# A change to a kernel

A Trainium2 kernel in raw Bass. Each change is traced through the code before it is run; then its result is given, and at the end why.

## The inputs

From the reference program:

~~~python
D_MODEL = 1024
BATCH = 1
SEQ = 256
DEPTH = 2
D_MIX = D_MODEL
GLA_HEADS = 4
GLA_DV = D_MIX // 2 // GLA_HEADS
GLA_DK = GLA_DV // 2
GLA_RANK = 16
GLA_GATE_NORM = 16.0
HG_HEADS = 4
HG_DK = 128
HG_DV = D_MIX // 2 // HG_HEADS
CHUNK = 64
D_FF_DENSE = 2816
N_EXPERTS = 8
TOP_K = 2
D_FF_EXPERT = 3584
PLE_DIM = 256
EPS = 1e-6
HEAD_EPS = 1e-5
F_MIN = 1e-6
GLA_QK = GLA_HEADS * GLA_DK
GLA_V = GLA_HEADS * GLA_DV
HG_K = HG_HEADS * HG_DK
HG_V = HG_HEADS * HG_DV
IN_SPLIT_SIZES = (GLA_QK, GLA_QK, GLA_V, GLA_V, GLA_RANK, GLA_RANK,
                  HG_K, HG_K, HG_K, HG_V, HG_V)
D_IN_PROJ = sum(IN_SPLIT_SIZES)
kernel_name = "hybrid_gla_hgrn2_moe_bidir_encoder"
_drawn_inputs = setup_inputs
def setup_inputs(seed: int = 0) -> dict:
    key = jax.random.key(seed)
    ks = jax.random.split(key, 24)
    f32 = jnp.float32
    def nrm(k, shape, fan_in):
        return jax.random.normal(k, shape, f32) * (fan_in ** -0.5)
    def gain(k, shape):
        return 1.0 + 0.05 * jax.random.normal(k, shape, f32)
    n_dense = (DEPTH + 1) // 2
    n_moe = DEPTH // 2
    return {
        "x": jax.random.normal(ks[0], (BATCH, SEQ, D_MODEL), f32),
        "p": jax.random.normal(ks[1], (DEPTH, BATCH, SEQ, PLE_DIM), f32),
        "w_in": nrm(ks[2], (DEPTH, D_MODEL, D_IN_PROJ), D_MODEL),
        "gla_wg2": nrm(ks[3], (DEPTH, 2, GLA_RANK, GLA_QK), GLA_RANK),
        "gla_bg": 0.1 * jax.random.normal(ks[4], (DEPTH, 2, GLA_QK), f32),
        "hg_lb_logits": jax.random.normal(ks[5], (DEPTH, 2, HG_K), f32),
        "gla_onorm": gain(ks[6], (DEPTH, GLA_DV)),
        "hg_onorm": gain(ks[7], (DEPTH, HG_DV)),
        "w_out": nrm(ks[8], (DEPTH, D_MIX, D_MODEL), D_MIX),
        "norm_mix": gain(ks[9], (DEPTH, D_MODEL)),
        "norm_ffn": gain(ks[10], (DEPTH, D_MODEL)),
        "w_dense_gate": nrm(ks[11], (n_dense, D_MODEL, D_FF_DENSE), D_MODEL),
        "w_dense_up": nrm(ks[12], (n_dense, D_MODEL, D_FF_DENSE), D_MODEL),
        "w_dense_down": nrm(ks[13], (n_dense, D_FF_DENSE, D_MODEL), D_FF_DENSE),
        "w_router": nrm(ks[14], (n_moe, D_MODEL, N_EXPERTS), D_MODEL),
        "w_exp_gate": nrm(ks[15], (n_moe, N_EXPERTS, D_MODEL, D_FF_EXPERT), D_MODEL),
        "w_exp_up": nrm(ks[16], (n_moe, N_EXPERTS, D_MODEL, D_FF_EXPERT), D_MODEL),
        "w_exp_down": nrm(ks[17], (n_moe, N_EXPERTS, D_FF_EXPERT, D_MODEL), D_FF_EXPERT),
        "w_ple_proj": nrm(ks[18], (DEPTH, PLE_DIM, D_MODEL), PLE_DIM),
        "w_ple_gate": nrm(ks[19], (DEPTH, D_MODEL, D_MODEL), D_MODEL),
        "norm_ple": gain(ks[20], (DEPTH, D_MODEL)),
        "norm_final": gain(ks[21], (D_MODEL,)),
    }
def setup_inputs(seed=0):
    import zlib
    import numpy as np
    out = dict(_drawn_inputs(seed))
    spreads = {}
    factors = {}
    for name, (base, spread) in spreads.items():
        noise = np.random.default_rng([zlib.crc32(name.encode()), seed]).standard_normal(out[name].shape)
        drawn = base * np.exp(spread * noise) if base else spread * noise
        out[name] = __import__('jax').numpy.asarray(drawn.astype(out[name].dtype))
    for name, factor in factors.items():
        out[name] = (out[name] * factor).astype(out[name].dtype)
    return out
~~~

## The kernel

This version passes the check below. Parts that the changes do not touch are left out, as marked.

~~~python
from contextlib import ExitStack
import concourse.bass as bass
import numpy as np
from concourse import mybir
F32 = mybir.dt.float32
BF16 = mybir.dt.bfloat16
F32R = mybir.dt.float32r
I32 = mybir.dt.int32
U32 = mybir.dt.uint32
ACT = mybir.ActivationFunctionType
ALU = mybir.AluOpType
P = 128
D = 1024
T = 256
NT = T // P
KD = D // P
DEPTH = 2
EPS, HEAD_EPS, F_MIN = 1e-6, 1e-5, 1e-6
LN_F_MIN = -13.815510557964274
CHUNK = 64
# ... lines 21 to 24 left out
FG = 256
RING = 6
SLOT = 2048
SPLIT_RING = 3
SUB = 8
SUB_SCALE = 2.0 ** -14
LEVELS = (8, 16, 32)
# ... lines 32 to 39 left out
O_MASK = 0
# ... lines 41 to 44 left out
O_RST = O_ONE + P
NCONST = O_RST + T
HEADS = [[(u, 64 * hh, 64, 2 * u + hh) for hh in range(2)] for u in range(2)] + \
        [[(u, 0, P, 4 + u - 2)] for u in range(2, 6)]
PAIRS = [[(hd, t) for hd in heads for t in range(NT)] for heads in HEADS]
GROUPS_OF = [2 * len(p) for p in PAIRS]
NGROUP = sum(GROUPS_OF)
GROUP0 = [sum(GROUPS_OF[:u]) for u in range(6)]
# ... lines 53 to 69 left out
    for L in range(DEPTH):
# ... lines 71 to 84 left out
    for n, (name, engine) in enumerate(order):
# ... lines 86 to 88 left out
def trunk_kernel(nc, x, p, w_in, gla_wg2, gla_bg, hg_lb_logits, gla_onorm, hg_onorm, w_out, norm_mix,
# ... lines 90 to 92 left out
    with ctx:
        def sb(name, shape, dt=F32):
            return ctx.enter_context(nc.sbuf_tensor(name, shape, dt))
        def sem(name):
            return ctx.enter_context(nc.semaphore(name))
        def shared(first, second):
            places = []
            for tiles in (first, second):
                with ExitStack() as scope:
                    places.append([scope.enter_context(nc.sbuf_tensor(name, shape, dt)) for name, shape, dt in tiles])
            size = max(sum(4 * int(np.prod(shape[1:])) for _, shape, _ in tiles) for tiles in (first, second))
            ctx.enter_context(nc.sbuf_tensor("place_of_" + first[0][0], [P, size // 4], F32))
            return places
# ... lines 106 to 116 stand in the diff
            [("SG", [P, 2, 512], F32), ("HS", [P, 2, 512], F32), ("HH", [P, 2, 512], F32R),
             ("HL", [P, 2, 512], F32R), ("VH", [P, KD, CAP], F32R), ("VL", [P, KD, CAP], F32R),
             ("YH", [P, D], F32R), ("YL", [P, D], F32R), ("PICK", [P, NT, CAP], F32), ("PICKT", [P, T], F32R)])
        NF = G[:, 0, 0:4, :].rearrange("p a b -> p (a b)")
        CST = sb("CST", [P, NCONST])
        RV = sb("RV", [NROW, P])
        RC = sb("RC", [P, NROW])
        LB = sb("LB", [P, 4, 8])
        LBX = sb("LBX", [P, 6, 8])
        TOT = sb("TOT", [P, 2, 6, 4])
        EF = sb("EF", [P, 2, 6, 4])
        WG2 = sb("WG2", [2 * RANK, DEPTH, 2, T])
        GLT = sb("GLT", [2 * RANK, T])
        PIN = sb("PIN", [P, DEPTH, NT, PLE])
        PH = sb("PH", [P, 2, T], F32R)
        PL = sb("PL", [P, 2, T], F32R)
# ... lines 133 to 136 left out
        HST = sb("HST", [P, 3, 16])
        ZB = sb("ZB", [1, 512], BF16)
        RT = sb("RT", [P, 24, 16])
# ... lines 140 to 145 left out
        psum = [ctx.enter_context(nc.psum_tensor(f"bank{i}", [P, 512], F32)) for i in range(8)]
# ... lines 147 to 152 left out
        reset = CST[:, O_RST:O_RST + T]
# ... lines 154 to 156 left out
        high_ready = sem("high_ready")
        split_ready = sem("split_ready")
# ... lines 159 to 162 left out
        slot_full = [sem(f"slot_full{i}") for i in range(RING)]
# ... lines 164 to 174 left out
        forget_ready = sem("forget_ready")
        logf_ready = sem("logf_ready")
        softplus_step = sem("softplus_step")
        sums_ready = sem("sums_ready")
        edge_ready = sem("edge_ready")
        diff_ready = sem("diff_ready")
        exp_ready = sem("exp_ready")
        diag_ready = sem("diag_ready")
        decayed_ready = sem("decayed_ready")
        score_full = sem("score_full")
        masked = sem("masked")
        summed = sem("summed")
        av_done = sem("av_done")
        osq = sem("head_squares")
# ... lines 189 to 224 left out
        assert ND % 2 == 1 and NG % 2 == 0 and (3 * NG) % RING == 0
        UNITS = []
        for L in range(DEPTH):
            UNITS += [("in", L, part, piece) for part, piece, form, _ in PROJ if form != "decay"]
# ... lines 229 to 233 left out
                UNITS += [("dd", ND - 1), ("pp", L)] + [("pg", L, n) for n in range(4)]
        U0 = {u: n for n, u in enumerate(UNITS)}
        UE = len(UNITS)
        TAIL = [("pp", 1)] + [("pg", 1, n) for n in range(4)]
        NSMALL = 9 + 3 * DEPTH
# ... lines 239 to 250 stand in the diff
            sp.dma_start(h[:, :, :], x[0].rearrange("(t p) d -> p t d", p=P)).then_inc(x_in, 16)
            small = [
                (CST[:, :], consts),
                (RV[C_MIX:C_MIX + 16, :], norm_mix.rearrange("l (k p) -> (l k) p", p=P)),
                (RV[C_FFN:C_FFN + 16, :], norm_ffn.rearrange("l (k p) -> (l k) p", p=P)),
# ... lines 256 to 270 left out
            def load(n, src, further=0):
                if not isinstance(further, int) or n + further >= RING:
                    sp.wait_ge(split_ready, further + n - RING + 1)
                dst = ring[:, n % RING, :].rearrange("p (k n) -> p k n", k=src.shape[1])
                sp.dma_start(dst, src).then_inc(slot_full[n % RING], 16)
# ... lines 276 to 325 left out
            sp.dma_start(out[0].rearrange("(t p) d -> p t d", p=P), hn[:, :, :]).then_inc(out_done, 16)
# ... lines 327 to 336 left out
        def data(eng, name):
            _, engine, n = number[name]
            eng.wait_ge(emptied[engine], n)
        @block.tensor
        def _(pe):
            mm = nc.tensor.matmul
            def split(n, further=0):
                pe.wait_ge(split_ready, n + 1 + further)
# ... lines 345 to 378 left out
            nc.tensor.transpose(psum[7][:, 0:NROW], RV[:, :], ident[0:NROW, 0:NROW]).then_inc(filled, 1)
# ... lines 380 to 400 left out
            def scan(L):
                data(pe, ("hfb", 1, L))
                data(pe, ("hv", 1, L))
                waiting = []
                def scores(g, ins):
                    n = L * NGROUP + g
# ... lines 407 to 409 left out
                    for keys, k_ap, q_ap in ins:
                        last = mm(psum[4 + n % 4][keys, c * P:(c + 1) * P], k_ap, q_ap, start=True, stop=True)
                        c += keys.stop == P
                    last.then_inc(score_full, 1)
                def weighted(g, sources, head, t, first, final):
                    n = L * NGROUP + g
                    if g % 2:
                        pe.wait_ge(masked, n + 1)
                    else:
# ... lines 419 to 445 stand in the diff
                            if len(waiting) > 2:
                                weighted(*waiting.pop(0))
                for w in waiting:
                    weighted(*w)
            def mix_out(L):
                pe.wait_ge(y_ready, L + 1)
                turn_tokens(("yT", L), 4)
                for n in range(4):
                    tokens(psum[n], cols(split(U0[("out", L, n)])), (XH, XL)).then_inc(filled, 1)
            def dense():
                for n in range(4):
                    data(pe, ("mix", 0, n))
                for b in range(4):
                    mm(psum[b][:, :], ZB[0:1, 0:P], ZB[0:1, :], start=True, stop=False, skip_group_check=True)
                first = U0[("dg", 0)]
                def gate_up(half, n, further, free):
                    for c in range(2):
                        if free is not None:
                            pe.wait_ge((silu_ready, hs_ready)[c], free)
                        columns(psum[4 + c + 2 * half], cols(split(n + c, further))).then_inc(gu_full[c], 1)
# ... lines 466 to 486 left out
            def route():
# ... lines 488 to 503 left out
                mm(bank[:, 16:24], ones, m[:, 8:16], start=False, stop=True).then_inc(filled, 1)
# ... lines 505 to 512 left out
            def job(j):
# ... lines 514 to 519 left out
                def gate_or_up(f, half, which, n, on, wait):
# ... lines 521 to 527 left out
                def turn(f, half, wait):
# ... lines 529 to 544 left out
                def step(f, half, n, on, wait, turn_wait=True, first=False):
                    gate_or_up(f, half, 0, n, on, wait)
                    turn(f - 1, 1 - half, turn_wait)
                    gate_or_up(f, half, 1, n + 1, on, wait)
# ... lines 549 to 555 left out
                step(1, 1, UE + 2, further, False, turn_wait=False, first=True)
                step(2, 0, UE + 5, further, True, turn_wait=False)
# ... lines 558 to 568 left out
                for t in range(NT):
                    for c in range(2):
                        bank, place = psum[4 + 2 * t + c][:, :], PICKT[:, t * P:(t + 1) * P]
                        mm(bank, place, YH[:, c * 512:(c + 1) * 512], start=True, stop=False)
                        mm(bank, place, YL[:, c * 512:(c + 1) * 512], start=False, stop=True).then_inc(scat_full, 1)
            def ple(L, base, further):
# ... lines 575 to 579 left out
                for n in range(4):
                    tokens(psum[n], w, (PH, PL), 2, slice(n * FG, (n + 1) * FG)).then_inc(filled, 1)
                for n in range(4):
                    tokens(psum[4 + n], cols(split(base + 1 + n, further)), (XH, XL)).then_inc(filled, 1)
            for L in range(DEPTH):
# ... lines 585 to 589 left out
                if L == 0:
                    dense()
                    ple(0, U0[("pp", 0)], 0)
# ... lines 593 to 600 left out
        def both_ways(t, offset, m, step):
            return part_of(t, offset, [[step + m, 2], [2 * m, T // (2 * m)], [1, m]])
        @block.scalar
        def _(act):
            fn = nc.scalar.activation
            def take(name, bank):
                act.wait_ge(filled, number[name][0])
# ... lines 608 to 614 stand in the diff
            def scaled_high(name, first_bank, column):
                for b in range(4):
                    bank = take(name + (b,), first_bank + b)
                    for c in range(2):
                        col = column(2 * b + c)
                        last = fn(XH[:, 2 * b + c, :], bank[:, c * T:(c + 1) * T], ACT.Copy, scale=RC[:, col:col + 1])
                    last.then_inc(xh_ready, 1)
            for n in range(SPLIT_RING):
                high(n)
            act.wait_ge(lb_shifted, 1)
            fn(LBX[:, 3:5, :], LBX[:, 1:3, :], ACT.Exp).then_inc(lb_exp, 1)
            fn(WRH[:, :, :], WR[:, :, :], ACT.Copy).then_inc(router_high, 1)
            def norm(r):
                if r == 0:
                    act.wait_ge(x_in, 16)
                else:
                    act.wait_ge(h_ready, r)
                for t in range(NT):
                    fn(hn[:, t, :], h[:, t, :], ACT.Square, accum_out=STAT[:, 0, r, t:t + 1]).then_inc(squares, 1)
# ... lines 634 to 645 stand in the diff
                    if engine == "a":
                        bank = take((part, piece, L), PROJ_BANK[part, piece])
                        two = bank[:, :].rearrange("p (a n) -> p a n", a=2)
                        if form == "tok":
                            c = piece * FG + (512 if part == "hr" else 0)
                            fn(SR[:, :, c:c + FG], two, ACT.Silu).then_inc(emptied["a"], 1)
                        elif part == "hq":
                            fn(Q[:, 2 + 2 * piece:4 + 2 * piece, :], two, ACT.Silu).then_inc(emptied["a"], 1)
                        else:
                            d, u = (0 if part == "hff" else 1), 2 + 2 * piece
                            fn(G[:, d, u:u + 2, :], two, ACT.Sigmoid)
# ... lines 657 to 692 stand in the diff
                high(last_unit + 2)
                scaled_high(("yT", L), 4, lambda k: (C_GON if k < 4 else C_HON) + L)
                high(last_unit + 3)
                for n in range(4):
                    follow(("out", L, n))
            def dense():
                first = U0[("dg", 0)]
                def step(f, half, turns, wait):
                    n = first + 3 * (f if isinstance(f, int) else 2 - half) + 2
# ... lines 702 to 704 left out
                    fn(SG[:, half, :], psum[4 + 2 * half][:, :], ACT.Silu).then_inc(silu_ready, 1)
# ... lines 706 to 714 left out
                    fn(HH[:, half, :], HS[:, half, :], ACT.Copy).then_inc(hh_ready, 1)
# ... lines 716 to 726 left out
            def gather_high(j):
                for b in range(2):
                    act.wait_ge(gather_full, 2 * j + b + 1)
                    for k in range(4 * b, 4 * b + 4):
                        c = C_FFN + KD + k
                        last = fn(VH[:, k, :], psum[2 + b][:, (k % 4) * P:(k % 4 + 1) * P], ACT.Copy,
                                  scale=RC[:, c:c + 1])
                    last.then_inc(vh_ready, 1)
            def job(j):
                base, jt = NG * j, 3 * NG // RING * j
                def silu(f, half, wait):
# ... lines 738 to 740 left out
                    fn(SG[:, half, 0:FG], psum[4 + 2 * half][:, 0:FG], ACT.Silu).then_inc(e_silu, 1)
                def turned(f, half, wait):
# ... lines 743 to 745 left out
                    fn(HH[:, half, 0:FG], psum[2 + half][:, 0:FG], ACT.Copy).then_inc(e_hh, 1)
                def step(f, half, n, turns, wait, turned_wait):
                    silu(f, half, wait)
                    turned(f - 1, 1 - half, turned_wait)
# ... lines 750 to 755 left out
                fn(PICKT[:, :], psum[2][:, 0:T], ACT.Copy).then_inc(pickT_ready, 1)
# ... lines 757 to 774 left out
                for c in range(2):
                    fn(YH[:, c * 512:(c + 1) * 512], psum[c][:, :], ACT.Copy).then_inc(yh_ready, 1)
                gather_high(j + 1)
                high(UE + 3 * NG + 2, jt)
            def ple(L, base, turns):
                fn(PH[:, :, :], take(("pT", L), 7)[:, :].rearrange("p (a n) -> p a n", a=2),
                   ACT.Copy).then_inc(xh_ready, 1)
# ... lines 782 to 784 left out
                for n in range(4):
# ... lines 786 to 788 left out
                    fn(SG[:, n % 2, :], bank[:, :], ACT.Sigmoid).then_inc(emptied["a"], 1)
                    if L == 0 or n < 1:
                        high(base + SPLIT_RING + 1 + n, turns)
            for L in range(DEPTH):
# ... lines 793 to 800 left out
                else:
                    for t in range(NT):
                        act.wait_ge(rt_shift, t + 1)
                        fn(RT[:, 2, t * 8:(t + 1) * 8], RT[:, 1, t * 8:(t + 1) * 8], ACT.Exp,
                           accum_out=RT[:, 3, t:t + 1]).then_inc(rt_exp, 1)
# ... lines 806 to 810 left out
                    further = 3 * NG // RING * nj
                norm(3 * L + 2)
                ple(L, U0[("pp", 0)] if L == 0 else UE, further)
            norm(6)
        @block.gpsimd
# ... lines 816 to 841 stand in the diff
            tt, ts, stt = nc.vector.tensor_tensor, nc.vector.tensor_scalar, nc.vector.scalar_tensor_tensor
            steps = [0]
            def link(ins):
                steps[0] += 1
                ins.then_inc(dve_step, 1)
                dve.wait_ge(dve_step, steps[0])
            def take(name, bank):
                dve.wait_ge(filled, number[name][0])
                return psum[bank]
# ... lines 851 to 857 stand in the diff
            nc.vector.memset(JC[:, :, :], 0.0)
            link(nc.vector.memset(EF[:, :, :, :], 1.0))
            for n in range(SPLIT_RING):
                low(n)
            nc.vector.tensor_copy(RC[:, :], take("rows", 7)[:, 0:NROW]).then_inc(emptied["v"], 1)
            data(dve, "rows")
            l0, l1 = RC[:, C_LB:C_LB + 8], RC[:, C_LB + 8:C_LB + 16]
            link(tt(LBX[:, 0, :], l0, l1, ALU.max))
            tt(LBX[:, 1, :], l0, LBX[:, 0, :], ALU.subtract)
            tt(LBX[:, 2, :], l1, LBX[:, 0, :], ALU.subtract).then_inc(lb_shifted, 1)
            dve.wait_ge(lb_exp, 1)
            link(tt(LBX[:, 5, :], LBX[:, 3, :], LBX[:, 4, :], ALU.add))
            link(nc.vector.reciprocal(LBX[:, 0, :], LBX[:, 5, :]))
            tt(LBX[:, 1, :], LBX[:, 3, :], LBX[:, 0, :], ALU.mult)
            link(tt(LBX[:, 2, :], LBX[:, 4, :], LBX[:, 0, :], ALU.mult))
# ... lines 873 to 877 left out
            tt(WRL[:, :, :], WR[:, :, :], WRH[:, :, :].bitcast(F32), ALU.subtract).then_inc(router_ready, 1)
            def scaled_low(name, first_bank, column, high_count):
                for b in range(4):
                    dve.wait_ge(xh_ready, high_count + b + 1)
                    bank = take(name + (b,), first_bank + b)
                    for c in range(2):
                        col = column(2 * b + c)
                        last = stt(XL[:, 2 * b + c, :], bank[:, c * T:(c + 1) * T], RC[:, col:col + 1],
                                   XH[:, 2 * b + c, :].bitcast(F32), ALU.mult, ALU.subtract)
                    last.then_inc(emptied["v"], 1)
            def norm(r, col):
                dve.wait_ge(squares, 2 * r + 2)
                ts(STAT[:, 1, r, :], STAT[:, 0, r, :], 1.0 / D, EPS, ALU.mult, ALU.add).then_inc(mean_ready, 1)
                dve.wait_ge(root_ready, r + 1)
                link(nc.vector.reciprocal(STAT[:, 0, r, :], STAT[:, 2, r, :]))
                for t in range(NT):
                    last = ts(hn[:, t, :], h[:, t, :], STAT[:, 0, r, t:t + 1], None, ALU.mult)
                if col is None:
                    link(last)
                    dve.wait_ge(last_in, 16)
                    tt(hn[:, :, :], hn[:, :, :], NF[:, :].unsqueeze(1).to_broadcast([P, NT, D]),
                       ALU.mult).then_inc(h_ready, 1)
                    return
# ... lines 901 to 906 stand in the diff
                        two = bank[:, :].rearrange("p (a n) -> p a n", a=2)
                    if part == "glr":
                        nc.vector.tensor_copy(GLT[:, :], bank[0:2 * RANK, 0:T]).then_inc(emptied["v"], 1)
                    elif part == "gq":
                        ts(Q[:, 0:2, :], two, float(P // 2) ** -0.5, None, ALU.mult).then_inc(emptied["v"], 1)
                    elif part == "gk":
                        nc.vector.tensor_copy(K[:, 0, 0:2, :], two)
                        nc.vector.tensor_copy(K[:, 1, 0:2, :], two).then_inc(emptied["v"], 1)
                    elif part == "z":
                        for u in range(2):
                            c = C_BG + 4 * L + 2 * piece + u
                            last = ts(G[:, piece, u, :], bank[:, u * T:(u + 1) * T], RC[:, c:c + 1], None, ALU.add)
                        last.then_inc(emptied["v"], 1)
                    elif part in ("gv", "hv"):
                        c = (0 if part == "gv" else 512) + piece * FG
                        nc.vector.tensor_copy(V[:, :, c:c + FG], two).then_inc(emptied["v"], 1)
                    if form != "decay" and U0[("in", L, part, piece)] + SPLIT_RING <= last_unit:
                        low(U0[("in", L, part, piece)] + SPLIT_RING)
                    if part == "gq":
                        data(dve, ("hq", 1, L))
                        ts(Q[:, 2:6, :], Q[:, 2:6, :], float(P) ** -0.5, None, ALU.mult)
                        data(dve, ("hfb", 1, L))
                        for d in range(2):
                            for u in range(4):
                                c = 4 * d + u
                                ts(K[:, d, 2 + u, :], K[:, d, 2 + u, :], LB[:, 2 + L, c:c + 1], None, ALU.mult)
                                last = ts(G[:, d, 2 + u, :], G[:, d, 2 + u, :], LB[:, 2 + L, c:c + 1],
# ... lines 934 to 1008 stand in the diff
                link(nc.vector.reciprocal(HST[:, 0, :], HST[:, 2, :]))
                for g in range(2):
                    for t in range(NT):
                        for hd in range(4):
                            n, c = 8 * g + 4 * t + hd, 512 * g + hd * P
                            last = stt(hn[:, t, c:c + P], psum[2 * g + t][:, hd * P:(hd + 1) * P],
                                       HST[:, 0, n:n + 1], SR[:, t, c:c + P], ALU.mult, ALU.mult)
                last.then_inc(y_ready, 1)
                low(last_unit + 1)
                low(last_unit + 2)
                scaled_low(("yT", L), 4, lambda k: (C_GON if k < 4 else C_HON) + L, 17 * L + 4)
                low(last_unit + 3)
                for n in range(4):
                    two = take(("mix", L, n), n)[:, :].rearrange("p (a n) -> p a n", a=2)
                    hv = h[:, :, n * FG:(n + 1) * FG]
                    tt(hv, two, hv, ALU.add).then_inc(emptied["v"], 1)
                    low(U0[("out", L, n)] + SPLIT_RING)
                data(dve, ("mix", L, 3))
                nc.vector.memset(LBX[:, 0, 0:1], 0.0).then_inc(h_ready, 1)
            def dense():
                first = U0[("dg", 0)]
                def step(f, half, further):
                    static = isinstance(f, int)
                    n = first + 3 * (f if static else 2 - half) + 2
# ... lines 1033 to 1038 left out
                    tt(HS[:, half, :], psum[5 + 2 * half][:, :], SG[:, half, :], ALU.mult).then_inc(hs_ready, 1)
                    low(first + 4 if static and f == 0 else n + 1, further)
                    dve.wait_ge(hh_ready, f + 1)
                    tt(HL[:, half, :], HS[:, half, :], HH[:, half, :].bitcast(F32), ALU.subtract).then_inc(hidden_ready, 1)
# ... lines 1043 to 1052 left out
                for t in range(NT):
                    for c in range(2):
                        hv = h[:, t, c * 512:(c + 1) * 512]
                        last = tt(hv, psum[2 * t + c][:, :], hv, ALU.add)
                last.then_inc(h_ready, 1)
            def route():
# ... lines 1059 to 1061 left out
                for t in range(NT):
                    w = slice(8 * t, 8 * t + 8)
                    link(nc.vector.max(RT[:, 5, w], lg[:, w]))
                    ts(sh[:, w], lg[:, w], RT[:, 5, 8 * t:8 * t + 1], None, ALU.subtract).then_inc(rt_shift, 1)
# ... lines 1066 to 1082 left out
                tt(picks, RT[:, 9, :], RT[:, 10, :], ALU.add).then_inc(rt_mask, 1)
# ... lines 1084 to 1110 left out
            def picks(j):
# ... lines 1112 to 1114 left out
                for t in range(NT):
                    ts(PICK[:, t, :], iota, PLACE[:, t:t + 1], None, ALU.is_equal).then_inc(pick_ready, 1)
# ... lines 1117 to 1124 left out
            def job(j):
# ... lines 1126 to 1129 left out
                def hidden(f, half, wait):
# ... lines 1131 to 1134 left out
                    tt(HS[:, half, 0:FG], psum[5 + 2 * half][:, 0:FG], SG[:, half, 0:FG], ALU.mult).then_inc(e_hid, 1)
                def turned(f, half):
                    dve.wait_ge(e_hh, base + f + 1)
                    tt(HL[:, half, 0:FG], psum[2 + half][:, 0:FG], HH[:, half, 0:FG].bitcast(F32),
                       ALU.subtract).then_inc(e_ht, 1)
                def step(f, half, n, on, wait):
                    turned(f - 1, 1 - half)
                    low(UE + n, on)
                    hidden(f, half, wait)
# ... lines 1144 to 1167 left out
                for t in range(NT):
                    for c in range(2):
                        dve.wait_ge(scat_full, 4 * j + 2 * t + c + 1)
                        hv = h[:, t, c * 512:(c + 1) * 512]
                        stt(hv, psum[4 + 2 * t + c][:, :], GATE[:, t:t + 1], hv,
                            ALU.mult, ALU.add).then_inc(scat_done, 1)
                low(UE + 3 * NG + 2, further)
            def ple(L, base, further):
                dve.wait_ge(xh_ready, 17 * L + 13)
                two = take(("pT", L), 7)[:, :].rearrange("p (a n) -> p a n", a=2)
                tt(PL[:, :, :], two, PH[:, :, :].bitcast(F32), ALU.subtract).then_inc(emptied["v"], 1)
                scaled_low(("normT", 3 * L + 2), 3, lambda k: C_PLE + KD * L + k, 17 * L + 13)
                low(base + SPLIT_RING, further)
                for n in range(4):
                    bank = take(("pp", L, n), n)
                    data(dve, ("pg", L, n))
                    tt(HS[:, n % 2, :], bank[:, :], SG[:, n % 2, :], ALU.mult).then_inc(emptied["v"], 1)
                    data(dve, ("pp", L, n))
                    hv = h[:, :, n * FG:(n + 1) * FG]
# ... lines 1187 to 1228 left out
    for i, (shape, dtype) in enumerate(_OUTS):
# ... lines 1230 to 1235 left out
~~~

## The check

Each version is built for the chip and then run in the instruction-level simulator with its race detector on. The run must end, and the outputs must be finite and agree with the reference within bounds. A version can fail by a data race, a semaphore race, a deadlock, NaN or inf, wrong values, a read of memory that it has not written, or a refusal by the build. The simulator fills memory that was never written with NaN and refuses most reads of bytes that still belong to an earlier tile.

## Change 1, to the kernel above

~~~diff
--- before.py
+++ after.py
@@ -106,11 +106,10 @@
         ring = sb("ring", [P, RING, SLOT])
         h = sb("h", [P, NT, D])
         hn = sb("hn", [P, NT, D])
-        XH = sb("XH", [P, KD, T], F32R)
-        XL = sb("XL", [P, KD, T], F32R)
-        (B, X, A), (WH, WL) = shared(
-            [("B", [P, 2, 6, T], F32), ("X", [P, 2, 8, 2, T], F32), ("A", [P, 4, 512], F32)],
-            [("WH", [P, SPLIT_RING, SLOT], F32R), ("WL", [P, SPLIT_RING, SLOT], F32R)])
+        (XH, XL), (X2,) = shared([("XH", [P, KD, T], F32R), ("XL", [P, KD, T], F32R)],
+                                 [("X2", [P, 8, 2, T], F32)])
+        (W,), (X,) = shared([("W", [P, SPLIT_RING, 2, SLOT], F32R)], [("X", [P, SPLIT_RING, 8, 2, T], F32)])
+        assert 8 * 2 * T == 2 * SLOT
         (V, SR, Q, K, G), (SG, HS, HH, HL, VH, VL, YH, YL, PICK, PICKT) = shared(
             [("V", [P, NT, D], F32), ("SR", [P, NT, D], F32), ("Q", [P, 6, T], F32), ("K", [P, 2, 6, T], F32),
              ("G", [P, 2, 6, T], F32)],
@@ -239,12 +238,18 @@
         def col_view(w):
             return w.rearrange("(k p) n -> p k n", p=P)
         def cols(s):
-            return [w[:, s, :].rearrange("p (k n) -> p k n", k=KD) for w in (WH, WL)]
+            return [W[:, s, i, :].rearrange("p (k n) -> p k n", k=KD) for i in range(2)]
         def rows(s):
-            return [w[:, s, :].rearrange("p (k n) -> p k n", k=2) for w in (WH, WL)]
+            return [W[:, s, i, :].rearrange("p (k n) -> p k n", k=2) for i in range(2)]
+        def decayed(L, u):
+            last = U0[("in", L, "hv", 1)]
+            return X2[:, :, :, :] if u % 3 == 2 else X[:, (last - 2 + u % 3) % SPLIT_RING, :, :, :]
+        def masked_scores(L, n):
+            slot = U0[("in", L, "hv", 1)] % SPLIT_RING
+            return X[:, slot, 0:4, :, :].rearrange("p a d t -> p a (d t)")[:, n % 4, :]
         def part_of(t, offset, dims):
-            a = t[:, :, :, :] if len(t.shape) == 4 else (t[:, :, :] if len(t.shape) == 3 else t[:, :, :, :, :])
-            return bass.AP(a.tensor, offset, [a.ap[0]] + [[s, n] for s, n in dims])
+            a = t[(slice(None),) * len(t.shape)]
+            return bass.AP(a.tensor, a.offset + offset, [a.ap[0]] + [[s, n] for s, n in dims])
         block = ctx.enter_context(nc.Block())
         @block.sync
         def _(sp):
@@ -419,27 +424,29 @@
                         pe.wait_ge(summed, n // 2 + 1)
                     o = psum[t + 2 * (head // 4)][:, (head % 4) * P:(head % 4 + 1) * P]
                     for c, s in enumerate(sources):
-                        last = mm(o, A[:, n % 4, c * P:(c + 1) * P], V[:, s, head * P:(head + 1) * P],
+                        last = mm(o, masked_scores(L, n)[:, c * P:(c + 1) * P], V[:, s, head * P:(head + 1) * P],
                                   start=(first and c == 0), stop=(final and c == len(sources) - 1),
                                   skip_group_check=True)
                     last.then_inc(av_done, 1)
                 g = 0
                 for u in range(6):
-                    b, n = (L * 6 + u) % 2, L * 6 + u
+                    xb, n = decayed(L, u), L * 6 + u
                     pe.wait_ge(diag_ready, 2 * n + 2)
-                    pe.wait_ge(decayed_ready, 10 * n + 10)
+                    pe.wait_ge(decayed_ready, 10 * n + 4)
                     for (_, p0, kd, head), t in PAIRS[u]:
                         dims, at = slice(p0, p0 + kd), slice(t * P, (t + 1) * P)
                         cross = 1 - t
                         half = [slice(t * P, t * P + CHUNK), slice(t * P + CHUNK, (t + 1) * P)]
                         whole = slice(0, P)
-                        groups = [[(whole, X[dims, b, 1, d, at], X[dims, b, 0, d, at]) for d in range(2)] +
-                                  [(whole, X[dims, b, s, 0, at], X[dims, b, s, 1, at]) for s in (2, 3)],
-                                  [(whole, X[dims, b, 4, 0, at], X[dims, b, 4, 1, at])] +
-                                  [(slice(d * CHUNK, (d + 1) * CHUNK), X[dims, b, 6, d, half[d]], X[dims, b, 5, d, at])
+                        groups = [[(whole, xb[dims, 1, d, at], xb[dims, 0, d, at]) for d in range(2)] +
+                                  [(whole, xb[dims, s, 0, at], xb[dims, s, 1, at]) for s in (2, 3)],
+                                  [(whole, xb[dims, 4, 0, at], xb[dims, 4, 1, at])] +
+                                  [(slice(d * CHUNK, (d + 1) * CHUNK), xb[dims, 6, d, half[d]], xb[dims, 5, d, at])
                                    for d in range(2)] +
-                                  [(whole, X[dims, b, 7, cross, 0:P], X[dims, b, 7, cross, P:2 * P])]]
+                                  [(whole, xb[dims, 7, cross, 0:P], xb[dims, 7, cross, P:2 * P])]]
                         for i, ins in enumerate(groups):
+                            if i == 1:
+                                pe.wait_ge(decayed_ready, 10 * n + 10)
                             scores(g, ins)
                             waiting.append((g, [[t, t], [t, t, 1 - t]][i], head, t, i == 0, i == 1))
                             g += 1
@@ -608,7 +615,7 @@
                 return psum[bank]
             def high(n, turns=0):
                 act.wait_ge(slot_full[n % RING], 16 * (n // RING + 1) + 16 * turns)
-                fn(WH[:, n % SPLIT_RING, :], ring[:, n % RING, :], ACT.Copy).then_inc(high_ready, 1)
+                fn(W[:, n % SPLIT_RING, 0, :], ring[:, n % RING, :], ACT.Copy).then_inc(high_ready, 1)
             def follow(u):
                 used(act, u)
                 high(U0[u] + SPLIT_RING)
@@ -634,12 +641,13 @@
                 act.wait_ge(mean_ready, r + 1)
                 fn(STAT[:, 2, r, :], STAT[:, 1, r, :], ACT.Sqrt).then_inc(root_ready, 1)
                 data(act, "rows")
-            def head_squares(g):
-                for t in range(NT):
-                    for hd in range(4):
-                        n = 8 * g + 4 * t + hd
-                        fn(hn[:, t, 512 * g + hd * P:512 * g + (hd + 1) * P], psum[2 * g + t][:, hd * P:(hd + 1) * P],
-                           ACT.Square, accum_out=HST[:, 0, n:n + 1]).then_inc(osq, 1)
+            def head_squares(L, u):
+                act.wait_ge(av_done, L * NGROUP + GROUP0[u] + GROUPS_OF[u])
+                for (_, _, _, head), t in PAIRS[u]:
+                    n = 8 * (head // 4) + 4 * t + head % 4
+                    fn(hn[:, t, head * P:(head + 1) * P],
+                       psum[2 * (head // 4) + t][:, (head % 4) * P:(head % 4 + 1) * P],
+                       ACT.Square, accum_out=HST[:, 0, n:n + 1]).then_inc(osq, 1)
             def mixer(L):
                 last_unit = U0[("in", L, "hv", 1)]
                 for part, piece, form, engine in PROJ:
@@ -657,36 +665,37 @@
                             fn(K[:, d, u:u + 2, :], two, ACT.Sigmoid, scale=-1.0).then_inc(emptied["a"], 1)
                     if form != "decay" and U0[("in", L, part, piece)] + SPLIT_RING <= last_unit:
                         follow(("in", L, part, piece))
-                act.wait_ge(forget_ready, L + 1)
-                fn(G[:, :, 2:6, :], G[:, :, 2:6, :], ACT.Ln).then_inc(logf_ready, 1)
-                data(act, ("z", 1, L))
-                soft = hn[:, 0, :].rearrange("p (d u t) -> p d u t", d=2, u=2)
-                fn(soft, G[:, :, 0:2, :], ACT.Abs).then_inc(softplus_step, 1)
-                act.wait_ge(softplus_step, 3 * L + 1)
-                fn(soft, soft, ACT.Exp, scale=-1.0).then_inc(softplus_step, 1)
-                act.wait_ge(softplus_step, 3 * L + 2)
-                fn(soft, soft, ACT.Ln, bias=1.0).then_inc(softplus_step, 1)
+                    if part == "gk":
+                        act.wait_ge(forget_ready, L + 1)
+                        fn(G[:, :, 2:6, :], G[:, :, 2:6, :], ACT.Ln).then_inc(logf_ready, 1)
+                    if (part, piece) == ("z", 1):
+                        data(act, ("z", 1, L))
+                        soft = hn[:, 0, :].rearrange("p (d u t) -> p d u t", d=2, u=2)
+                        fn(soft, G[:, :, 0:2, :], ACT.Abs).then_inc(softplus_step, 1)
+                        act.wait_ge(softplus_step, 3 * L + 1)
+                        fn(soft, soft, ACT.Exp, scale=-1.0).then_inc(softplus_step, 1)
+                        act.wait_ge(softplus_step, 3 * L + 2)
+                        fn(soft, soft, ACT.Ln, bias=1.0).then_inc(softplus_step, 1)
                 act.wait_ge(sums_ready, L + 1)
                 for d, place, c in ((0, 0, 1), (0, 3, 2), (1, 1, 2), (1, 2, 1)):
                     fn(EF[:, d, :, place], TOT[:, d, :, c], ACT.Exp).then_inc(edge_ready, 1)
                 for u in range(6):
-                    n, b = L * 6 + u, (L * 6 + u) % 2
+                    n, xb = L * 6 + u, decayed(L, u)
                     act.wait_ge(diff_ready, 5 * n + 1)
-                    fn(X[:, b, 1, :, :], X[:, b, 0, :, :], ACT.Exp, scale=-1.0).then_inc(exp_ready, 1)
-                    fn(X[:, b, 0, :, :], X[:, b, 0, :, :], ACT.Exp).then_inc(exp_ready, 1)
+                    fn(xb[:, 1, :, :], xb[:, 0, :, :], ACT.Exp, scale=-1.0).then_inc(exp_ready, 1)
+                    fn(xb[:, 0, :, :], xb[:, 0, :, :], ACT.Exp).then_inc(exp_ready, 1)
                     for i, m in enumerate(LEVELS):
                         act.wait_ge(diff_ready, 5 * n + 2 + i)
                         for role in range(2):
-                            v = X[:, b, 2 + i, role, :]
+                            v = xb[:, 2 + i, role, :]
                             fn(v, v, ACT.Exp, scale=1.0 if role else -1.0).then_inc(exp_ready, 1)
-                    fn(X[:, b, 5, :, :], B[:, :, u, :], ACT.Exp).then_inc(exp_ready, 1)
+                    fn(xb[:, 5, :, :], G[:, :, u, :], ACT.Exp).then_inc(exp_ready, 1)
                     act.wait_ge(diff_ready, 5 * n + 5)
-                    fn(X[:, b, 6, :, :], X[:, b, 6, :, :], ACT.Exp).then_inc(exp_ready, 1)
-                    if u == 3:
-                        act.wait_ge(av_done, L * NGROUP + GROUP0[2])
-                        head_squares(0)
-                act.wait_ge(av_done, (L + 1) * NGROUP)
-                head_squares(1)
+                    fn(xb[:, 6, :, :], xb[:, 6, :, :], ACT.Exp).then_inc(exp_ready, 1)
+                    if u > 2:
+                        head_squares(L, u - 3)
+                for u in range(3, 6):
+                    head_squares(L, u)
                 act.wait_ge(omean, L + 1)
                 fn(HST[:, 2, :], HST[:, 1, :], ACT.Sqrt).then_inc(oroot, 1)
                 high(last_unit + 1)
@@ -816,26 +825,26 @@
         def _(pool):
             for L in range(DEPTH):
                 for u in range(6):
-                    n, b = L * 6 + u, (L * 6 + u) % 2
+                    n, xb = L * 6 + u, decayed(L, u)
                     def times(dst, src, other, ready):
                         pool.wait_ge(exp_ready, 10 * n + ready)
                         nc.gpsimd.tensor_tensor(dst, src, other, ALU.mult).then_inc(decayed_ready, 1)
                     for i, m in enumerate(LEVELS):
-                        v = both_ways(X, (b * 8 + 2 + i) * 2 * T, m, 0)
+                        v = both_ways(xb, (2 + i) * 2 * T, m, 0)
                         times(v, v, both_ways(K, u * T, m, 6 * T), 3 + 2 * i)
-                        v = X[:, b, 2 + i, 1, :]
+                        v = xb[:, 2 + i, 1, :]
                         times(v, v, Q[:, u, :], 4 + 2 * i)
-                    times(X[:, b, 5, :, :], X[:, b, 5, :, :], part_of(Q, u * T, [[0, 2], [1, T]]), 9)
-                    times(X[:, b, 6, :, :], X[:, b, 6, :, :], K[:, :, u, :], 10)
+                    times(xb[:, 5, :, :], xb[:, 5, :, :], part_of(Q, u * T, [[0, 2], [1, T]]), 9)
+                    times(xb[:, 6, :, :], xb[:, 6, :, :], K[:, :, u, :], 10)
                     pool.wait_ge(edge_ready, 4 * L + 4)
                     pool.wait_ge(decayed_ready, 10 * n + 8)
-                    o5, o6, o7 = ((b * 8 + a) * 2 * T for a in (5, 6, 7))
+                    o5, o6, o7 = (a * 2 * T for a in (5, 6, 7))
                     ef = u * 4
-                    times(part_of(X, o7, [[T, 2], [CHUNK, 2], [1, CHUNK]]),
-                          part_of(X, o6, [[T + P, 2], [CHUNK, 2], [1, CHUNK]]),
+                    times(part_of(xb, o7, [[T, 2], [CHUNK, 2], [1, CHUNK]]),
+                          part_of(xb, o6, [[T + P, 2], [CHUNK, 2], [1, CHUNK]]),
                           part_of(EF, ef, [[24, 2], [1, 2], [0, CHUNK]]), 10)
-                    times(part_of(X, o7 + P, [[T, 2], [CHUNK, 2], [1, CHUNK]]),
-                          part_of(X, o5 + P, [[T - P, 2], [CHUNK, 2], [1, CHUNK]]),
+                    times(part_of(xb, o7 + P, [[T, 2], [CHUNK, 2], [1, CHUNK]]),
+                          part_of(xb, o5 + P, [[T - P, 2], [CHUNK, 2], [1, CHUNK]]),
                           part_of(EF, ef + 2, [[24, 2], [1, 2], [0, CHUNK]]), 10)
         @block.vector
         def _(dve):
@@ -851,7 +860,7 @@
             def low(n, further=0):
                 dve.wait_ge(high_ready, n + 1 + further)
                 s = n % SPLIT_RING
-                tt(WL[:, s, :], ring[:, n % RING, :], WH[:, s, :].bitcast(F32), ALU.subtract).then_inc(split_ready, 1)
+                tt(W[:, s, 1, :], ring[:, n % RING, :], W[:, s, 0, :].bitcast(F32), ALU.subtract).then_inc(split_ready, 1)
             nc.vector.memset(WG2[:, :, :, :], 0.0).then_inc(zeroed, 1)
             nc.vector.memset(ZB[:, :], 0.0)
             nc.vector.memset(JF[:, :], 0.0)
@@ -901,6 +910,44 @@
                 last.then_inc(hn_ready, 1)
             def mixer(L):
                 last_unit = U0[("in", L, "hv", 1)]
+                g2 = G[:, :, 0:2, :].rearrange("p d u t -> p d (u t)")
+                soft = hn[:, 0, :].rearrange("p (d n) -> p d n", d=2)
+                def chunk_sums(units):
+                    for u in units:
+                        nc.vector.tensor_tensor_scan(G[:, 0, u, :], reset, G[:, 0, u, :], 0.0, ALU.mult, ALU.add)
+                        back = part_of(G, (6 + u) * T + T - 1, [[-1, T]])
+                        last = nc.vector.tensor_tensor_scan(back, reset, back, 0.0, ALU.mult, ALU.add)
+                    return last
+                def difference(u, part):
+                    n, xb = L * 6 + u, decayed(L, u)
+                    if part == 0:
+                        if u >= 3:
+                            dve.wait_ge(score_full, L * NGROUP + GROUP0[u - 2])
+                        tt(part_of(xb, 0, [[T, 2], [SUB, T // SUB], [1, SUB]]),
+                           part_of(G, u * T, [[6 * T, 2], [SUB, T // SUB], [1, SUB]]),
+                           part_of(G, u * T + SUB // 2 - 1, [[6 * T, 2], [SUB, T // SUB], [0, SUB]]),
+                           ALU.subtract).then_inc(diff_ready, 1)
+                    if part < 3:
+                        m = LEVELS[part]
+                        for role, first, step in ((0, 0, 6 * T), (1, 6 * T, -6 * T)):
+                            last = tt(both_ways(xb, (2 + part) * 2 * T + role * T, m, 0),
+                                      both_ways(G, first + u * T, m, step),
+                                      part_of(G, first + u * T + m - 1 + role,
+                                              [[step + (1, -1)[role], 2], [2 * m, T // (2 * m)], [0, m]]),
+                                      ALU.subtract)
+                        last.then_inc(diff_ready, 1)
+                    else:
+                        tt(part_of(xb, 6 * 2 * T, [[T, 2], [CHUNK, 4], [1, CHUNK]]),
+                           part_of(TOT, u * 4, [[24, 2], [1, 4], [0, CHUNK]]),
+                           part_of(G, u * T, [[6 * T, 2], [CHUNK, 4], [1, CHUNK]]),
+                           ALU.subtract).then_inc(diff_ready, 1)
+                def diagonal(u):
+                    n, xb = L * 6 + u, decayed(L, u)
+                    dve.wait_ge(exp_ready, 10 * n + 2)
+                    stt(xb[:, 0, :, :], xb[:, 0, :, :], SUB_SCALE, part_of(Q, u * T, [[0, 2], [1, T]]),
+                        ALU.mult, ALU.mult).then_inc(diag_ready, 1)
+                    stt(xb[:, 1, :, :], xb[:, 1, :, :], SUB_SCALE, K[:, :, u, :],
+                        ALU.mult, ALU.mult).then_inc(diag_ready, 1)
                 for part, piece, form, engine in PROJ:
                     if engine == "v":
                         bank = take((part, piece, L), PROJ_BANK[part, piece])
@@ -934,75 +981,46 @@
                                           LB[:, L, c:c + 1], ALU.mult, ALU.add)
                         link(last)
                         ts(G[:, :, 2:6, :], G[:, :, 2:6, :], F_MIN, None, ALU.max).then_inc(forget_ready, 1)
-                dve.wait_ge(softplus_step, 3 * L + 3)
-                data(dve, ("z", 1, L))
-                g2 = G[:, :, 0:2, :].rearrange("p d u t -> p d (u t)")
-                soft = hn[:, 0, :].rearrange("p (d n) -> p d n", d=2)
-                link(stt(g2, g2, 0.0, soft, ALU.min, ALU.subtract))
-                link(ts(g2, g2, 1.0 / 16.0, LN_F_MIN, ALU.mult, ALU.max))
-                dve.wait_ge(logf_ready, L + 1)
-                for d in range(2):
-                    for u in range(6):
-                        last = nc.vector.tensor_tensor_scan(B[:, d, u, :], reset, G[:, d, u, :], 0.0,
-                                                            ALU.mult, ALU.add)
-                link(last)
-                link(nc.vector.tensor_copy(TOT[:, :, :, :], B[:, :, :, CHUNK - 1:T:CHUNK]))
-                back = B[:, 1, :, :]
-                link(tt(back, G[:, 1, :, :], back, ALU.subtract))
-                chunks = part_of(B, 6 * T, [[T, 6], [CHUNK, 4], [1, CHUNK]])
-                tt(chunks, chunks, part_of(TOT, 24, [[4, 6], [1, 4], [0, CHUNK]]), ALU.add).then_inc(sums_ready, 1)
-                dve.wait_ge(sums_ready, L + 1)
-                def differences(u):
-                    n, b = L * 6 + u, (L * 6 + u) % 2
-                    if n >= 2:
-                        dve.wait_ge(score_full, ((n - 1) // 6) * NGROUP + GROUP0[(n - 1) % 6])
-                    x0 = b * 8 * 2 * T
-                    tt(part_of(X, x0, [[T, 2], [SUB, T // SUB], [1, SUB]]),
-                       part_of(B, u * T, [[6 * T, 2], [SUB, T // SUB], [1, SUB]]),
-                       part_of(B, u * T + SUB // 2 - 1, [[6 * T, 2], [SUB, T // SUB], [0, SUB]]),
-                       ALU.subtract).then_inc(diff_ready, 1)
-                    for i, m in enumerate(LEVELS):
-                        for role, first, step in ((0, 0, 6 * T), (1, 6 * T, -6 * T)):
-                            last = tt(both_ways(X, x0 + (2 + i) * 2 * T + role * T, m, 0),
-                                      both_ways(B, first + u * T, m, step),
-                                      part_of(B, first + u * T + m - 1 + role,
-                                              [[step + (1, -1)[role], 2], [2 * m, T // (2 * m)], [0, m]]),
-                                      ALU.subtract)
-                        last.then_inc(diff_ready, 1)
-                    tt(part_of(X, x0 + 6 * 2 * T, [[T, 2], [CHUNK, 4], [1, CHUNK]]),
-                       part_of(TOT, u * 4, [[24, 2], [1, 4], [0, CHUNK]]),
-                       part_of(B, u * T, [[6 * T, 2], [CHUNK, 4], [1, CHUNK]]),
-                       ALU.subtract).then_inc(diff_ready, 1)
-                def diagonal(u):
-                    n, b = L * 6 + u, (L * 6 + u) % 2
-                    dve.wait_ge(exp_ready, 10 * n + 2)
-                    stt(X[:, b, 0, :, :], X[:, b, 0, :, :], SUB_SCALE, part_of(Q, u * T, [[0, 2], [1, T]]),
-                        ALU.mult, ALU.mult).then_inc(diag_ready, 1)
-                    stt(X[:, b, 1, :, :], X[:, b, 1, :, :], SUB_SCALE, K[:, :, u, :],
-                        ALU.mult, ALU.mult).then_inc(diag_ready, 1)
+                    if (part, piece) == ("z", 1):
+                        dve.wait_ge(logf_ready, L + 1)
+                        chunk_sums(range(2, 6))
+                        dve.wait_ge(softplus_step, 3 * L + 3)
+                        data(dve, ("z", 1, L))
+                        link(stt(g2, g2, 0.0, soft, ALU.min, ALU.subtract))
+                        link(ts(g2, g2, 1.0 / 16.0, LN_F_MIN, ALU.mult, ALU.max))
+                        link(chunk_sums(range(2)))
+                        nc.vector.tensor_copy(TOT[:, 0, :, :], G[:, 0, :, CHUNK - 1:T:CHUNK])
+                        nc.vector.tensor_copy(TOT[:, 1, :, :], G[:, 1, :, 0:T:CHUNK]).then_inc(sums_ready, 1)
+                        dve.wait_ge(sums_ready, L + 1)
+                    if (part, piece) == ("gv", 1):
+                        for i in range(4):
+                            difference(0, i)
+                    elif (part, piece) == ("hv", 0):
+                        diagonal(0)
+                        for i in range(4):
+                            difference(1, i)
                 def mask(g):
                     n = L * NGROUP + g
                     w = 384 if g % 2 else 512
                     dve.wait_ge(score_full, n + 1)
                     if n >= 4:
                         dve.wait_ge(av_done, n - 3)
-                    tt(A[:, n % 4, 0:w], psum[4 + n % 4][:, 0:w], CST[:, O_MASK + (g % 2) * 512:][:, 0:w],
+                    tt(masked_scores(L, n)[:, 0:w], psum[4 + n % 4][:, 0:w], CST[:, O_MASK + (g % 2) * 512:][:, 0:w],
                        ALU.mult).then_inc(masked, 1)
                 def add_up(g):
                     n = L * NGROUP + g
                     dve.wait_ge(masked, n + 1)
-                    tt(A[:, n % 4, 0:256], A[:, n % 4, 0:256], A[:, n % 4, 256:512], ALU.add).then_inc(summed, 1)
-                differences(0)
-                diagonal(0)
+                    a = masked_scores(L, n)
+                    tt(a[:, 0:256], a[:, 0:256], a[:, 256:512], ALU.add).then_inc(summed, 1)
                 for u in range(6):
-                    if u < 5:
-                        differences(u + 1)
                     for g in range(GROUPS_OF[u]):
                         mask(GROUP0[u] + g)
                         if g % 2:
                             add_up(GROUP0[u] + g - 1)
                         if g == 1 and u < 5:
                             diagonal(u + 1)
+                        if g < 4 and u < 4:
+                            difference(u + 2, g)
                 dve.wait_ge(osq, 16 * L + 16)
                 ts(HST[:, 1, :], HST[:, 0, :], 1.0 / P, HEAD_EPS, ALU.mult, ALU.add).then_inc(omean, 1)
                 dve.wait_ge(oroot, L + 1)
~~~

### Trace

1. The hunks in order.
 - Allocation: X2 (16 KiB per partition) takes the place of XH/XL (2 × 8 KiB). X (3 slots of 8·2·256 floats, 16 KiB each) takes the place of W (3 × 2 × 2048 floats). B, A, WH and WL go.
 - Helpers: `cols`/`rows` index W; `decayed(L,u)`, `masked_scores(L,n)`; `part_of` adds `a.offset`.
 - PE scan: reads `xb`, waits `10*n+4`, then `10*n+10` before the second group.
 - Scalar: `high` writes W; `head_squares` goes per unit; Ln and softplus move inside the PROJ loop; `xb` replaces X, and G replaces B.
 - Pool: `xb` replaces X.
 - Vector: `low` writes W; in-place scans in G; differences and diagonals are interleaved into PROJ.

2. Space. Old: XH+XL 16 KiB, plus max(B 12 + X 32 + A 8 = 52, 48) KiB. New: 16 + 48 KiB. It shrinks by 4 KiB.

3. Which slots hold which unit? With `last` = hv1, unit u%3==0 uses slot (last-2)%3, u%3==1 uses (last-1)%3, u%3==2 uses X2, and scores use slot last%3. The weights of the last three projection units sit in those slots. The vector branch places difference(0) after ("gv",1) and difference(1) after ("hv",0). If PROJ ends gv1, hv0, hv1, the slot of gv1 is (last-2)%3 and of hv0 (last-1)%3, a match. PROJ itself is left out, but UNITS follows its order and the names fit.

4. Are those weights dead when differences write X? At gv1, vector took filled for (gv,1), which PE increments on the last matmul, so W[last-2] has been read. Nothing refills it: `low`/`follow` run only where U0+3 <= last_unit. For `last` = hv1, `masked_scores` writes wait on score_full n+1; PE's scan begins with `data(pe, ("hv",1,L))`, after the hv1 matmuls. That closes.

5. X2 over XH/XL: the first difference(2, g) sits in the loop at u=0 after mask(0), which waits score_full 1, after PE finished all projections reading XH/XL. That closes. Later, `scaled_high(("yT"))` writes XH after PE's transposes, which wait y_ready, which follows osq 16L+16, av_done and hence every score read of X2. Pool's accesses to X2 for u=5 precede PE's score wait on decayed_ready, so those are done too.

6. `high(last_unit+1)` after the scan: which slot? (last+1)%3 = (last-2)%3, which holds unit 3's X. It runs after `omean`, which follows osq and so all av_done. last+2 is unit 4's slot; last+3 is the score slot. The `yT` section is unchanged. These close.

7. Reuse across units: difference(u+2) for u+2>=3 waits `score_full >= L*NGROUP + GROUP0[u'-2]`, with u' the target; GROUP0[u'-2] is the group count through unit u'-3. Unit 3 shares with unit 0 and waits GROUP0[1] = groups of unit 0. Exact. GROUPS_OF: PAIRS[0] is 4 pairs, so 8; units 2..5 have 2 pairs, so 4. For g<4, u<4 each unit issues four parts. Unit 3's differences are issued in u=1, after mask 8, beyond unit 0. Level parts 1 and 2 and part 3 follow part 0 in queue. Does reuse also need the ACT, Pool and diag accesses of the old unit? PE's score waits cover them: decayed 10n+10, diag 2n+2. Slot 7 of X is written by Pool after its own exp wait on the new unit, which follows diff. Slot 5 is written by ACT after diff 5n+4, in the same chain. These close.

8. The early wait `10*n+4` on PE: group 0 reads xb slots 0 and 1 (diag), then s=2,3. Pool's order is level 0 v, Q; level 1 v, Q: four increments. Slots 2 and 3 are exactly covered. Group 1 reads slots 4..7 and waits `10n+10`. Pool cores may complete instructions independently, yet a semaphore increment comes at each instruction's completion.
 Is decayed_ready met by different increments? All come from Pool, in order. Exact.

9. Pool's last `times` reads xb[6] and xb[5], waiting decayed 10n+8, which means increments 7 and 8 of this unit: slots 5 and 6. EF waits edge_ready. Good. The level v with both_ways(xb, (2+i)*2T, m, 0): offset now gets `a.offset`. For an index view `X[:, s, :, :, :]` a.offset is s·4096 elements; for full tensors it is 0. `t.shape` exists on an AP as `src.shape[1]` is used on one. `t[(slice,)*4]` on an AP slices it. The tensor's row step is a.ap[0], kept.

10. Does X, F32, read bytes that W writes as F32R? The PE reads F32 X, as the prior version did over shared places. X2 over the F32R pair is the same arrangement. `.bitcast` in `low` is on the slice `W[:, s, 0, :]`, as before.

11. In-place scans. Old backward sum: TOT + G − prefix = suffix including the element. New: a scan over the reversed row with `reset`. The reset mask is 0 at chunk starts (position 0, 64, ...). Reversed: index k=0 is t=255, k=64 is t=191, the last position of chunk 2. Resetting at 64-multiples gives the suffix per chunk. Equal. `back` offset (6+u)·T + T−1 with step −1: element (d=1,u,t=255). Legal? The DVE takes a step ±1. The in-place output overlaps its input exactly, the same addresses in the same order; a scan has no 2-port mode listed. TOT: d=0 at t = 63,127..; d=1 at t=0,64,... Correct totals.

12. Order in vector: `chunk_sums(range(2,6))` after logf_ready, whose Ln wrote G 2:6. Then `g2` stt, ts, then link(chunk_sums(range(2))). The link before it covers ts. The last link waits for its own increment; earlier scans complete on the same in-order engine, so TOT reads after it are safe. The forward scan of u in range(2,6) is not itself linked but precedes the linked ops. sums_ready is waited before differences. TOT's first copy completes before the second.

13. Does ACT's early Ln wait on something unreachable? ACT, at part "gk", waits forget_ready, which vector increments under `part == "gq"`. The Ln line sits outside `if engine == "a"`, so it runs when the loop reaches gk. Vector at gq waits `data(hq,1)` and `data(hfb,1)`, so these precede gq. Question: does ACT's `follow` order block? `follow(("in", L, part, piece))` runs for every unit, issuing `used` and `high(U0+3)`. Vector's `low` at gq precedes its forget chain: low(U0[gq]+3) needs high of gq+3, which ACT issues at its loop step gq. ACT's step gk comes after gq if gq precedes gk. ACT at gk first follows gk, then waits forget_ready. Vector at gq needs only earlier things, provided gk is not before gq; with gk before gq: ACT would wait at gk, with high issued through gk+3, while vector's low(gq+3) would need gq+3 only after ACT passes gk. That deadlocks only in an order the unit list does not suggest. The PROJ order is left out; in names `gq` then `gk` is natural.

14. At ("z",1): ACT does Ln then data(z,1), emptied by vector at its own z step before the later waits. Vector waits logf_ready (ACT at gk) and softplus_step (ACT at z1). Vector's `low` on a z unit: form "decay" has no unit, so none. Within the ("z",1) step ACT waits nothing later from vector. If gk came after z in PROJ, vector would stall at z1 for logf while ACT needs gk's follow: `used(act, gk)` needs PE on gk weights, which vector's low supplies ahead by three; such a stall would be possible only for that order. z needs glr, and the moved code puts gv1 after z1. Unit K writes by vector at gk precede diagonal; Q and K are consumed by Pool only after exp_ready, after diff_ready at gv1.

15. Softplus in hn: `soft` is hn[:,0,:], now used during the projections. Does PE still read hn? hn's normT transposes precede the projections. Vector's stt reads soft before sums. head_squares writes hn much later. The first ACT Abs write follows z1, which needs XH, which needs the transposes. Closed.

16. ACT reading G for slot 5: `fn(xb[:,5], G[:, :, u, :])` comes after diff 5n+4, after sums_ready. Correct. G is next written in layer 1 projections; ordering is through av_done/y_ready. The HS/SG overlay of V (dense) is after mix. Layer 0's G reads finished before its last scores.

17. Is V valid for vector's difference at hv0? Not read. `diagonal(0)` at ("hv",0) waits exp 10n+2, which ACT issues after its PROJ loop and edge work. ACT's loop must get past hv1: for engine a parts and `follow` only to last-3. Does ACT need vector after hv0? `follow` of parts up to last_unit−3 waits PE `used`, independent of hv0 vector work. The bank of hv0 is emptied before. PE's hv1 needs low(last), issued at unit last−3. PE may need the bank emptied, also earlier. hr is an ACT part before gv presumably. No cycle.

18. head_squares(L,u): ACT at loop u=3 waits av_done through unit 0. Order of osq is a count of 16; units give 4+4+2·4 = 16. ACT blocks at u=3 for unit 0's av_done: PE's weighted lags by two groups (`len(waiting) > 2`), so unit 0's group 7 is weighted after group 9 is scored, i.e. group 9 of unit 1. It needs masks and unit 1's decay: ACT did u=1 already. At u=4 it waits unit 1, needing unit 2 scores; at u=5 unit 2's groups, needing unit 3's. ACT has issued u=3 before. Vector: mask of unit 1 groups, difference(3) issued in u=1 g 0..3; diagonal(2) at g=1 waits ACT u=2, done before. Then diagonal(4) at u=3 g=1 waits exp for unit 4, which ACT issues in u=4 before head_squares(1). diff(4) is issued in u=2. Fine. The PSUM banks: head_squares for unit 0 reads psum[0/1], heads 0,1, while PE still writes heads 2,3 of the same banks for unit 1.

19. That is the bank conflict to test. Unit 0: heads 0,1, t=0,1, banks 0 and 1. Unit 1: heads 2,3, banks 0 and 1 too, since bank is t+2*(head//4). ACT's wait covers only unit 0's av_done (8 groups). At u=3, PE proceeds to unit 1's `weighted` into bank 0/1 columns 256–511 with nothing holding it until ACT's reads finish. The old code waited GROUP0[2], that is units 0 and 1 both, before head_squares(0) read banks 0,1, and the whole layer before banks 2,3. The PSUM page in the Trainium skill says TensorE write against ScalarE read on one bank × quadrant collides even at disjoint columns.

20. Does timing or any wait order it? PE's unit 1 weighted waits only masked/summed, and those wait score_full and av_done. None depends on osq. ACT reaches u=3's head_squares after diff for unit 3, issued by vector in u=1 after mask(8..11); diff 5n+5 of unit 3 follows mask(11). ACT thus starts when mask(11) is done, while weighted 9..15 remain. Overlap is likely: PE writes groups 10–15 in banks 0/1 during eight or so ACT Squares. Likewise unit 2 (head 4) and unit 3 (head 5) share banks 2 and 3: head_squares(2) runs with unit 3 or 4 still accumulating. The remaining doubt is whether the check's detector flags same-bank access at disjoint columns.

21. Weighing: arithmetic, slots and waits close. The unordered access of ACT reads and PE writes on banks 0–3 during the scan is open, with no line ordering it. The forecast is a data race by PSUM bank conflict; the doubt is how strictly the check treats disjoint columns.

Verdict before the run: it fails with a data race (chance of passing: 36 in 100).

### Result

The version failed with a data race.

~~~text
PsumBankConflict: PSUM bank conflict (core 0): Activation READ(bank0) and the earlier PE WRITE(bank0) both use PSUM bank 0, partitions 0-31, and nothing orders them: the earlier instruction is PE instruction #886 and engine Activation is only synchronized with PE instructions through #883.
Prior Instruction I-1415 :  PE Matmult out=[dt.float32@bank0_set+256:[[512, 128], [1, 128]]] in=[dt.float32@V_set+1280:[[2048, 128], [1, 128]], dt.float32@X_set+4864:[[12288, 128], [1, 128]]] start_tensor_calc=False stop_tensor_calc=True tile_size=(128, 128) tile_position=(0, 0)  update:S[av_done]++1
Current Instruction I-5285 : ACT Activation wait:S[av_done]>=8 out=[dt.float32@hn_set:[[2048, 128], [1, 128]], dt.float32@HST_set:[[48, 128], [1, 1]]] in=[dt.float32@bank0_set:[[512, 128], [1, 128]], 0, 1, 0] func=ActivationFunctionType.Square  update:S[head_squares]++1
~~~

## Trying a fix

Steps 19 and 20 found this fault. The `Square` waits only for `av_done` 8, the groups of unit 0. The `Matmult` at `bank0_set+256`, head 2, token tile 0, belongs to unit 1. A repair must await all writers of a bank pair: 16 groups or 32.

~~~diff
--- before.py
+++ after.py
@@ -643,5 +643,5 @@
                 data(act, "rows")
             def head_squares(L, u):
-                act.wait_ge(av_done, L * NGROUP + GROUP0[u] + GROUPS_OF[u])
+                act.wait_ge(av_done, L * NGROUP + (GROUP0[2] if u < 2 else NGROUP))
                 for (_, _, _, head), t in PAIRS[u]:
                     n = 8 * (head // 4) + 4 * t + head % 4
~~~

Units 0 and 1 fill banks 0 and 1, units 2 to 5 fill banks 2 and 3, so the new counts cover every matmul into the bank being read. The longer waits risk a deadlock. The first blocks after unit 3's exponentials, and group 15 needs scores only up to group 17, in unit 2. The second comes after unit 5's exponentials. The main doubt is a later fault that the stop concealed. Chance of passing: 85 in 100.

The patched version passed the check.

The run confirms that 16 and 32 groups suffice and that the longer waits do not deadlock; the patched version was not run on a chip.

The patch cures the race and keeps the new layout and the early `Ln`, softplus and differences. It gives up squaring one unit while later units fill its banks. "must await all writers of a bank pair" is false: bank 0's last writer is group 13, so 14 would do there. Placing outputs by unit in the `o =` line and its readers is another place.

## Why change 1 failed

The rule goes by bank and partitions, whatever the columns; the PSUM page of the Trainium skill adds error 1004 and wrong data. Before the change, one wait on units 0 and 1 together guarded the first bank pair, and a wait on the whole layer guarded the other. A chip would be harmed whenever the read and the write overlap (not run).

The trace in hindsight. Step 19 decided it, with the right cause, and step 20 found no ordering wait.

False: step 20, "groups 10–15": `weighted(9)` also remains, and the message's pair fits it. Step 20, "eight or so ACT Squares": `PAIRS[0]` has 4 pairs, so 4. Step 13, "runs for every unit": only where `U0 + SPLIT_RING <= last_unit`.

Steps 3, 13, 14 and 17 rest on the left-out `PROJ`, step 11 on the left-out contents of `reset`.

The open doubt, whether disjoint columns are flagged, is settled: they are. The second conflict of step 20, in banks 2 and 3, was not reported. The patched version lacks it, since both banks are read after the whole layer's groups.

To carry over. When a PSUM read is moved earlier and its wait narrowed to one unit, list every unit that writes the same bank and quadrant, disjoint columns included, and check that each write is ordered before the read or after it.
